# A change to a kernel

A Trainium2 kernel in raw Bass. Each change is traced through the code before it is run; then its result is given, and at the end why.

## The inputs

From the reference program:

~~~python
D_MODEL = 1024
BATCH = 1
SEQ = 256
DEPTH = 2
N_MEM = 256
EPS = 1e-6
MOBA_HEADS = 8
MOBA_HEAD_DIM = 64
MOBA_BLOCK = 256
MOBA_TOPK = 3
MOBA_Q_CHUNK = 64
A_WIDTH = MOBA_HEADS * MOBA_HEAD_DIM
POOL_WINDOWS = (2, 4, 8, 16)
POOL_GROUP = 128
POOL_WIDTH = POOL_GROUP * len(POOL_WINDOWS)
EV_IN = 3 * A_WIDTH + POOL_WIDTH
EV_MIX = A_WIDTH + POOL_WIDTH
SGU_GROUPS = 4
SGU_GROUP = 128
SGU_CHUNK = 128
SGU_WIDTH = SGU_GROUPS * SGU_GROUP
DN_HEADS = 4
DN_HEAD_DIM = 128
DN_WIDTH = DN_HEADS * DN_HEAD_DIM
DN_CONV = 4
DN_CHUNK = 64
OD_SPLITS = [2 * SGU_WIDTH, 2 * SGU_WIDTH + 3 * DN_WIDTH,
             2 * SGU_WIDTH + 4 * DN_WIDTH, 2 * SGU_WIDTH + 4 * DN_WIDTH + DN_HEADS]
OD_IN = 2 * SGU_WIDTH + 4 * DN_WIDTH + 2 * DN_HEADS
OD_MIX = SGU_WIDTH + DN_WIDTH
XATTN_HEADS = 4
XATTN_HEAD_DIM = D_MODEL // XATTN_HEADS
D_FF = 256 * ((8 * D_MODEL // 3 + 255) // 256)
FFN_CONV = 3
N_EVEN = (DEPTH + 1) // 2
N_ODD = DEPTH // 2
RET_HEADS = 4
RET_DK = 256
NSA_HD = 64
def setup_inputs(seed=0):
    out = dict(first_inputs(seed))
    for name, value in second_inputs(seed + 1).items():
        if name != "x":
            out[name + "_2"] = value
    return out
def setup_inputs(seed=0):
    import zlib
    import numpy as np
    out = dict(_drawn_inputs(seed))
    spreads = {}
    factors = {'mem_norm': 8.0,
     'norm_xattn': 8.0,
     'sgu_ln_g': 8.0,
     'sgu_ln_b': 8.0,
     'sgu_b': 6.03,
     'dn_norm_g': 6.533,
     'norm_mix_g_2': 5.153,
     'cmp_pos_k_2': 8.0,
     'cmp_pos_v_2': 8.0,
     'norm_ffn_g_2': 5.214,
     'norm_final_g_2': 5.466}
    for name, (base, spread) in spreads.items():
        noise = np.random.default_rng([zlib.crc32(name.encode()), seed]).standard_normal(out[name].shape)
        drawn = base * np.exp(spread * noise) if base else spread * noise
        out[name] = __import__('jax').numpy.asarray(drawn.astype(out[name].dtype))
    for name, factor in factors.items():
        out[name] = (out[name] * factor).astype(out[name].dtype)
    return out
~~~

## The kernel

This version passes the check below. Parts that the changes do not touch are left out, as marked.

~~~python
from contextlib import ExitStack
import math
import numpy as np
import concourse.bass as bass
from concourse import mybir
F32 = mybir.dt.float32
F32R = mybir.dt.float32r
ALU = mybir.AluOpType
ACT = mybir.ActivationFunctionType
AX = mybir.AxisListType
P = 128
SEQ = 256
TT = SEQ // P
D = 1024
KT = D // P
EPS = 1e-6
# ... lines 17 to 29 left out
CMP_LEN, CMP_STRIDE = 32, 16
N_CMP = (SEQ - CMP_LEN) // CMP_STRIDE + 1
# ... lines 32 to 38 left out
HELD = 4
# ... lines 40 to 49 left out
def constants():
# ... lines 51 to 61 left out
        for lo, hi, k0, q0 in ((0, 256, 0, 0), (256, 384, 128, 128)):
# ... lines 63 to 74 left out
    end = np.arange(N_CMP) * CMP_STRIDE + CMP_LEN - 1
# ... lines 76 to 110 left out
        self.full, self.empty = full, empty
        self.used = [0] * len(full)
        self.uses = {}
    def take(self, pe, key, b):
        n = self.used[b]
        assert key not in self.uses, key
        self.uses[key] = (b, n)
        self.used[b] += 1
        if n:
            pe.wait_ge(self.empty[b], n)
    def wait_full(self, eng, key):
        b, n = self.uses[key]
        eng.wait_ge(self.full[b], n + 1)
    def wait_emptied(self, eng, key):
        b, n = self.uses[key]
        eng.wait_ge(self.empty[b], n + 1)
class Steps:
    def __init__(self, sem, names):
        self.sem, self.names, self.marked = sem, names, 0
    def mark(self, name):
        assert self.names[self.marked % len(self.names)] == name, (name, self.names[self.marked % len(self.names)])
        self.marked += 1
        return self.sem, 1
    def after(self, name, i=0):
        return self.sem, i * len(self.names) + self.names.index(name) + 1
def build(nc, I, consts, out):
    ctx = ExitStack()
    with ctx:
# ... lines 139 to 145 left out
        x_hi = sb("x_hi", [P, KT, SEQ], F32R)
        x_lo = sb("x_lo", [P, KT, SEQ], F32R)
        w_hi = sb("w_hi", [P, HELD, PIECE], F32R)
        w_lo = sb("w_lo", [P, HELD, PIECE], F32R)
        xs = sb("xs", [P, TT, D])
        E = sb("E", [P, 4, 512])
        PT = sb("PT", [P, 2, 512])
        ident = sb("ident", [P, P])
# ... lines 154 to 169 left out
        nothing = sb("nothing", [P, P + PIECE], F32R)
        half = sb("half", [P, 8])
        stats = sb("stats", [P, 8, 6])
        mv = sb("mv", [P, 8, 2])
        small = sb("small", [P, 24, 8])
        wba = sb("wba", [P, KT, 8])
        dn_row = sb("dn_row", [P, 2, 4])
        dn_g = sb("dn_g", [P, P])
# ... lines 178 to 199 left out
        c_level, o = at(o, 6, P)
# ... lines 201 to 223 left out
        d_gate, o = at(o, TT, 512)
        d_cv, o = at(o, 12, SEQ)
# ... lines 226 to 228 left out
        d_kd, o = at(o, 8, P)
        d_A, o = at(o, 8, P)
        d_QK, o = at(o, 8, P)
        o_inv = o
        d_B, o = at(o, 8, P)
        d_U, o = at(o, 8, P)
        d_T, o = at(o, 8, P)
        d_X, o = at(o, 8, P)
        d_state, o = at(o, 4, P)
        assert o <= REGION, o
        d_zu, o2 = at(o_inv, TT, 512)
        d_zv, o2 = at(o2, TT, 512)
        d_lng, o2 = at(o2, 512)
        d_lnb, o2 = at(o2, 512)
        d_ws, o2 = at(o2, 4, P)
        d_wsT, o2 = at(o2, 4, P)
# ... lines 245 to 284 left out
        d_vn = d_cv[:, 8:12, :].rearrange("p a b -> p (a b)").rearrange("p (e n) -> p e n", e=2)
        d_wT, d_u = d_B, d_T
        onehot = [E[:, 0, :], E[:, 1, :]]
        gain_row = xnT[:, 0:4, :].rearrange("p a b -> p (a b)")
        bank = [ctx.enter_context(nc.psum_tensor(f"bank{b}", [P, 512], F32)) for b in range(8)]
        full = [sem(f"bank_full{b}") for b in range(8)]
        empty = [sem(f"bank_empty{b}") for b in range(8)]
# ... lines 292 to 297 left out
        mixed_hi_ready = sem("mixed_hi_ready")
# ... lines 299 to 325 left out
        sgu = sem("sgu_rstd")
        sgu_stats = sem("sgu_stats")
        dn_act = sem("dn_act_steps")
        dn_dve = sem("dn_dve_steps")
        dn_pool = sem("dn_pool_steps")
# ... lines 331 to 457 left out
        def before_norm(key):
# ... lines 459 to 461 left out
            last = {"x": "mix", "f": "xo" if L < 2 else "out"}[key[1]]
# ... lines 463 to 466 left out
                return lambda k: g_both[:, k:k + 1]
            name = {"m": "norm_mix", "x": "norm_xattn", "f": "norm_ffn"}[key[1]] + ("_g_2" if L >= 2 else "")
            r0 = ROWS[name][0] + 8 * (L % 2)
            return lambda k: vecs[:, r0 + k:r0 + k + 1]
        def turned_bank(key, k):
# ... lines 472 to 482 stand in the diff
        xs_table = PT[0:NSA_HEADS, 0, 0:3 * P]
        scratch = nc.dram_tensor("distance_table", (P, NSA_HEADS, 3 * P), F32, kind="Internal").ap()
        class Head:
            def __init__(self, key, seq, ring_at, **kw):
                self.key, self.seq, self.at, self.kw = key, seq, ring_at, kw
        def causal_block1():
            out = []
            for a in range(A_HEADS):
                out.append(Head(("A", a), a, a, cross=False, n_exp=a,
                                q=lambda t, a=a: e_qT[:, a // 2, t * P:(t + 1) * P],
                                k=lambda n, a=a: e_kz[:, a, 0:n], bias=c_causal, gate=None,
                                v=lambda j, a=a: e_vz[:, j, a // 2, (a % 2) * P:(a % 2 + 1) * P],
                                half=(a // 2) % 2, first=a % 2 == 0, last=a % 2 == 1,
# ... lines 496 to 503 left out
        def nsa_heads(i):
            out = []
            for a in range(NSA_HEADS):
                for b, (kk, vv) in enumerate(((n_ks, n_vs), (n_kw, n_vw))):
                    g, par, n = a // 8, a % 2, 2 * a + b
                    out.append(Head(("N", i, n), 16 + i * 32 + n, n, cross=False, n_exp=8 + i * 32 + n,
# ... lines 510 to 514 left out
                                    half=(a // 2) % 2, first=(a % 2 == 0 and b == 0), last=(a % 2 == 1 and b == 1),
# ... lines 516 to 520 left out
        def _(pe):
            mm, tr = nc.tensor.matmul, nc.tensor.transpose
            def unit_at(name):
                return wait_landed(pe, name), 2 * (index[name] % 2)
            x_parts = (x_hi, x_lo)
# ... lines 526 to 544 left out
            def split_channel_major(name, x_hi, x_lo, key=None, second_half=None):
                b0 = 2 * (index[name] % 2)
                for p in range(PIECES):
# ... lines 548 to 554 left out
                    if p == 2 and second_half:
                        second_half()
# ... lines 557 to 559 left out
                    for k in range(4):
# ... lines 561 to 563 left out
                        stop = kh == 1 and k == 3 and (c % 2 == 1 or name not in AFTER_NORM)
                        m = mm(out_, view(w_hi)[:, k, :], x_hi[:, 4 * kh + k, :], start=start, stop=False)
                        if k == 0:
                            m.then_inc(piece_started, 1)
                        mm(out_, view(w_hi)[:, k, :], x_lo[:, 4 * kh + k, :], start=False, stop=False)
# ... lines 569 to 575 stand in the diff
                for k in range(KT):
                    if k == 2 and second_half:
                        second_half()
                    if k == 4 and after:
                        after()
# ... lines 581 to 586 stand in the diff
                        m = mm(bank[b0 + t][:, :], hi, view(w_hi), start=k == 0, stop=False)
                        if t == 0:
                            m.then_inc(piece_started, 1)
                        mm(bank[b0 + t][:, :], hi, view(w_lo), start=False, stop=False)
                        m = mm(bank[b0 + t][:, :], lo, view(w_hi), start=False, stop=k == KT - 1)
                        if k == KT - 1:
                            m.then_inc(full[b0 + t], 1)
            def rows_projection(tag, n_units, x_hi, x_lo, tiles, ready, before_last=None):
# ... lines 595 to 597 left out
                for u in range(n_units):
                    name = f"{tag}{u}"
                    ready(u)
                    for p in range(pieces(name)):
# ... lines 602 to 607 left out
                        for t in range(TT):
                            b = 2 * t + n
                            hi, lo = x_hi[:, kt, t * P:(t + 1) * P], x_lo[:, kt, t * P:(t + 1) * P]
# ... lines 611 to 633 left out
            def token_major(name, xT, c0=0, n=512, width=512, finish=True, banks=None, **kw):
                if name in SPLIT:
                    return split_token_major(name, *xT, **kw)
                s, b0 = unit_at(name)
                w = ring[:, s, 0:KT * width].rearrange("p (k n) -> p k n", k=KT)
                for t in range(TT):
                    b = banks[t] if banks else b0 + t
                    B.take(pe, (name, "t", t), b)
                    for k in range(KT):
                        m = mm(bank[b][:, 0:n], xT[:, k, t * P:(t + 1) * P], w[:, k, c0:c0 + n],
                               start=k == 0, stop=k == KT - 1)
                    m.then_inc(full[b], 1)
                if finish:
                    unit_done()
# ... lines 648 to 691 left out
            def values(hd):
# ... lines 693 to 706 left out
                first = kw["first"]
                if kw["extra"] is not None:
# ... lines 709 to 712 left out
                    first = False
# ... lines 714 to 813 left out
            for g in range(SGU_G):
                m = tr(bank[5][:, g * P:(g + 1) * P], d_ws[:, g, :], ident[:, :])
# ... lines 816 to 821 left out
            m.then_inc(full[4], 1)
            token_major("odg", x_parts)
            def token_major_heads(n, c0, b0):
                for t in range(TT):
                    B.take(pe, (n, t), b0 + t)
# ... lines 827 to 832 stand in the diff
            B.wait_emptied(pe, "wsT")
            for t in range(TT):
                B.take(pe, ("sgu", t), 6 + t)
                for g in range(SGU_G):
                    m = mm(bank[6 + t][:, g * P:(g + 1) * P], d_wsT[:, g, :], d_zv[:, t, g * P:(g + 1) * P], start=True, stop=True)
                m.then_inc(full[6 + t], 1)
            pe.wait_ge(*DA.after("silu2"))
            token_major_heads("vN", 8, 2)
            pe.wait_ge(*DV.after("squares"))
# ... lines 842 to 847 left out
            pe.wait_ge(*DV.after("g"))
# ... lines 849 to 852 left out
            for n, src, step in (("rowa", d_U, "diag_a"), ("rowb", d_T, "diag_b")):
                pe.wait_ge(*DV.after(step))
# ... lines 855 to 858 left out
            for n, c0, b0 in (("kk", 4, 0), ("kq", 0, 2)):
                for t in range(TT):
                    B.take(pe, (n, t), b0 + t)
                    for a in range(4):
                        m = mm(bank[b0 + t][:, a * P:(a + 1) * P], d_cv[:, 4 + a, t * P:(t + 1) * P],
# ... lines 864 to 875 stand in the diff
                        m = mm(bank[4 + t][:, a * P:(a + 1) * P], d_B[:, c, :], d_U[:, c, :], start=True, stop=True)
# ... lines 877 to 894 stand in the diff
                    m = mm(bank[4 + t][:, a * P:(a + 1) * P], d_kb[:, c, :], d_U[:, c, :], start=True, stop=True)
                m.then_inc(full[4 + t], 1)
                B.take(pe, ("u", t), 6 + t)
                for a in range(4):
# ... lines 899 to 941 stand in the diff
                L = 2 + i
                key, ffn_key = f"{L}m", f"{L}f"
                channel_major(f"{L}qr0", x_parts, key=key, second_half=lambda: turn_h(key, 1))
                channel_major(f"{L}qr1", x_parts)
                spread_rstd(key)
                for j in range(2):
                    channel_major(f"{L}kr{j}", x_parts)
                for j in range(4):
                    token_major(f"{L}vr{j}", x_parts)
                pe.wait_ge(rotated, i * 8 + 8)
                for a in range(RET_HEADS):
                    b = 4 + a % 2
                    B.take(pe, ("rs", L, a), b)
                    for lo, hi, k0, q0 in ((0, 256, 0, 0), (256, 384, P, P)):
# ... lines 956 to 1069 left out
        def _(sp):
# ... lines 1071 to 1093 left out
            def load_constants():
                for dst, name in ((c_pool.rearrange("p a b c -> p (a b c)"), "pool"), (c_causal, "causal"), (c_cum, "cum"),
# ... lines 1096 to 1098 left out
                    sp.dma_start(dst, consts[:, c:c + w]).then_inc(const_loads, 16)
                c = CONST["level0"][0]
                sp.dma_start(c_level.rearrange("p a b -> p (a b)"), consts[:, c:c + 6 * P]).then_inc(const_loads, 16)
                sp.dma_start(e_poolw, I["pool_w"][0].rearrange("g c d -> c g d")).then_inc(const_loads, 16)
                sp.dma_start(wba[:, :, :], I["od_w_in"][0][:, 3072:3080].rearrange("(k p) n -> p k n", p=P)).then_inc(const_loads, 16)
                sp.dma_start(dn_row[:, 0, :], I["dn_dt_bias"].broadcast_to([P, 4])).then_inc(const_loads, 16)
                sp.dma_start(dn_row[:, 1, :], I["dn_a_log"].broadcast_to([P, 4])).then_inc(const_loads, 16)
                sp.dma_start(dn_g[:, :], I["dn_norm_g"].broadcast_to([P, P])).then_inc(const_loads, 16)
                assert CONST_LOADS == 16
            for n, (name, halves) in enumerate(units):
# ... lines 1109 to 1112 left out
                for dst, src in halves:
                    sp.dma_start(dst(n % RING), src).then_inc(landed[n % RING], 16)
# ... lines 1115 to 1120 left out
        def _(pool):
            tt, ts = nc.gpsimd.tensor_tensor, nc.gpsimd.tensor_scalar
# ... lines 1123 to 1126 left out
            def reciprocal_rms(key):
                pool.wait_ge(ms_ready, RMS.index(key) + 1)
                if key == "mem":
                    tt(rstd2[:, :], ms2[:, :], half[:, 0:2], ALU.pow).then_inc(rstd_ready, 1)
# ... lines 1131 to 1134 left out
                else:
                    tt(rstd[:, :], ms[:, :], half[:, 0:2], ALU.pow).then_inc(rstd_ready, 1)
            def remainders(*names, first=0, end=None):
                for name in names:
                    for p in range(first, end or pieces(name)):
                        pool.wait_ge(w_hi_ready, first_piece[name] + (p + 1))
                        src, view = piece_of(name, index[name] % RING, p)
                        tt(view(w_lo), src, view(w_hi), ALU.subtract).then_inc(w_lo_ready, 1)
# ... lines 1143 to 1154 left out
            def ffn(L):
                remainders(f"{L}up0")
                reciprocal_rms(f"{L}f")
                remainders(*[f"{L}up{j}" for j in range(1, FF_UNITS)], *[f"{L}down{j}" for j in range(DOWN_UNITS)])
            ffn(0)
            remainders("ozu")
            reciprocal_rms("1m")
            nc.gpsimd.memset(d_xp[:, :, 0:DN_CONV - 1], 0.0)
            nc.gpsimd.memset(d_state, 0.0).then_inc(*DP.mark("zero_xp"))
            remainders("ozv", "odq", "odk")
            pool.wait_ge(*SG.after("stats"))
            ts(mv[:, 0:2, 1], mv[:, 0:2, 1], EPS, None, ALU.add)
            pool.drain()
            tt(mv[:, 0:2, 1], mv[:, 0:2, 1], half[:, 0:2], ALU.pow).then_inc(*sgu_pool.mark("rstd"))
# ... lines 1169 to 1186 stand in the diff
            for i in range(2):
                L = 2 + i
                remainders(f"{L}qr0")
                if i == 0:
                    reciprocal_rms("leave")
                    remainders(f"{L}qr1")
                    reciprocal_rms(f"{L}m")
                else:
                    reciprocal_rms(f"{L}m")
                    remainders(f"{L}qr1")
                remainders(f"{L}kr0", f"{L}kr1", f"{L}vr0")
                remainders(f"{L}vr1", f"{L}vr2", f"{L}vr3", f"{L}gr0")
                for r in range(8):
# ... lines 1200 to 1206 left out
                    tt(mv[:, r:r + 1, 1], mv[:, r:r + 1, 1], half[:, 0:1], ALU.pow).then_inc(gn_rstd, 1)
# ... lines 1208 to 1223 left out
        def _(act):
            A = nc.scalar.activation
            def copy(o, i_, **kw):
                return A(o, i_, ACT.Copy, **kw)
            def round_weights(name, first=0, end=None):
                if name not in SPLIT:
                    return
                s = wait_landed(act, name)
                for p in range(first, end or pieces(name)):
                    if first_piece[name] or p >= HELD:
                        act.wait_ge(piece_started, first_piece[name] + (p - HELD + 2))
                    src, view = piece_of(name, s, p)
                    copy(view(w_hi), src).then_inc(w_hi_ready, 1)
            def mixed_high(*name):
                for t in range(TT):
                    for q in range(2):
                        B.wait_full(act, (*name, t, q))
                        copy(x_hi[:, 4 * q:4 * q + 4, t * P:(t + 1) * P],
                             bank[4 + 2 * t + q][:, :].rearrange("p (a b) -> p a b", a=4)).then_inc(mixed_hi_ready, 1)
            def high_x(key, ks):
                z, g = NORMS.index(key), gains(key)
                for k in ks:
                    half_key, src = turned_bank(key, k)
                    B.wait_full(act, half_key)
                    copy(x_hi[:, k, :], src, scale=g(k)).then_inc(x_hi_ready, 1)
# ... lines 1249 to 1263 left out
            def exps(hd):
                kw, r = hd.kw, hd.at % 4
                if kw["cross"]:
# ... lines 1267 to 1269 left out
                    A(E[:, r, SEQ:512], bank[b][:, SEQ:512], ACT.Exp, bias=nmax[:, r, 1:2],
                      accum_out=sums[:, r, 1:2]).then_inc(empty[b], 1)
                else:
                    B.wait_emptied(act, (hd.key, "S"))
                    A(E[:, r, 0:P], E[:, r, 0:P], ACT.Exp, bias=nmax[:, r, 0:1], scale=-1.0, accum_out=sums[:, r, 0:1])
                    A(E[:, r, P:384], E[:, r, P:384], ACT.Exp, bias=nmax[:, r, 1:2], scale=-1.0,
                      accum_out=sums[:, r, 1:2]).then_inc(exp_ready, 1)
# ... lines 1277 to 1322 left out
            def ffn_conv(L):
# ... lines 1324 to 1336 left out
                for j in range(FF_UNITS):
# ... lines 1338 to 1344 left out
                    A(bank[4 + j % 2][:, :], f_y[j % 2][:, 0:2, :].rearrange("p a b -> p (a b)"), ACT.Silu).then_inc(ff_act, 1)
# ... lines 1346 to 1350 left out
            def load_block2():
                act.dma_start(gain_row, I["final_norm"].rearrange("(o n) -> o n", o=1).broadcast_to([P, D])).then_inc(gain_loads, 16)
                for dst, name in ((c_cos, "cos"), (c_sin, "sin"), (c_decay.rearrange("p a b -> p (a b)"), "decay"),
                                  (c_cmp.rearrange("p a b -> p (a b)"), "cmpmask")):
                    c, w = CONST[name]
                    act.dma_start(dst, consts[:, c:c + w]).then_inc(block2_loads, 16)
# ... lines 1357 to 1364 left out
            act.dma_start(d_lng, I["sgu_ln_g"].broadcast_to([P, 512])).then_inc(params_loaded, 16)
            act.dma_start(d_lnb, I["sgu_ln_b"].broadcast_to([P, 512])).then_inc(params_loaded, 16)
# ... lines 1367 to 1371 left out
            def silu(j):
                act.wait_ge(*DV.after(f"conv{j}"))
                v = d_cv[:, 4 * j:4 * j + 4, :]
                A(v, v, ACT.Silu).then_inc(*DA.mark(f"silu{j}"))
# ... lines 1376 to 1385 left out
            m.then_inc(*DA.mark("beta"))
            act.wait_ge(*DV.after("shifted"))
            A(small[:, 1, :], small[:, 0, :], ACT.Abs).then_inc(*DA.mark("abs"))
# ... lines 1389 to 1392 left out
            A(small[:, 3, :], small[:, 2, :], ACT.Ln, bias=1.0).then_inc(*DA.mark("softplus"))
            B.wait_full(act, "gc")
            copy(small[:, 6:8, :].rearrange("p a b -> p (a b)"), bank[5][:, 0:16])
            A(small[:, 8:10, :].rearrange("p a b -> p (a b)"), bank[5][:, 16:32], ACT.Exp).then_inc(empty[5], 1)
            B.wait_emptied(act, "ss")
            A(small[:, 10:12, :].rearrange("p a b -> p (a b)"), small[:, 20:22, :].rearrange("p a b -> p (a b)"),
              ACT.Ln).then_inc(*DA.mark("rates"))
            act.wait_ge(*DV.after("logs"))
            A(small[:, 16:19, :].rearrange("p a b -> p (a b)"), small[:, 16:19, :].rearrange("p a b -> p (a b)"),
              ACT.Exp).then_inc(*DA.mark("factors"))
            act.wait_ge(*DV.after("shift_a"))
            for c in range(8):
                m = A(d_A[:, c, :], d_A[:, c, :], ACT.Exp, bias=small[:, 14, c:c + 1], scale=-1.0)
            m.then_inc(*DA.mark("decay_a"))
            act.wait_ge(*DV.after("shift_b"))
            for c in range(8):
                m = A(d_QK[:, c, :], d_QK[:, c, :], ACT.Exp, bias=small[:, 15, c:c + 1])
            m.then_inc(*DA.mark("decay_b"))
            eye = ident[:, :].rearrange("p (o n) -> p o n", o=1).broadcast_to([P, 8, P])
            for t in range(TT):
                B.wait_full(act, ("rowa", t))
# ... lines 1414 to 1428 stand in the diff
            for i in range(2):
                L = 2 + i
                first_unit(f"{L}qr0", f"{L}m")
                for name in ("qr1", "kr0", "kr1", "vr0"):
                    round_weights(f"{L}{name}")
# ... lines 1434 to 1438 left out
                def retention_high(a):
                    for t in range(TT):
                        B.wait_full(act, ("rT", L, a, t))
                        copy(rt_hi[:, 4 * a:4 * a + 4, t * P:(t + 1) * P],
# ... lines 1443 to 1471 left out
                for t in range(TT):
                    B.wait_full(act, (f"{L}kv_c", "t", t))
                    copy(n_vw[:, t, :, 64:P], bank[4 + t][:, 0:P].rearrange("p (a b) -> p a b", a=2), scale=rstd[:, t:t + 1])
                    A(n_gate[:, t, :], bank[4 + t][:, P:P + 48], ACT.Sigmoid, scale=rstd[:, t:t + 1]).then_inc(empty[4 + t], 1)
                round_weights(f"{L}qn0", 0, HELD - 1)
                act.wait_ge(*ND.after("x", i))
                for j in range(2):
                    B.wait_full(act, ("hid", L, j))
                    A(n_hid[j], bank[6][0:2 * N_CMP, 0:256], ACT.Gelu_apprx_tanh).then_inc(empty[6], 1)
# ... lines 1481 to 1495 left out
                A(n_pc[:, :, :, 0:N_CMP].rearrange("p t a n -> p (t a) n"), n_pc[:, :, :, 0:N_CMP].rearrange("p t a n -> p (t a) n"),
                  ACT.Exp).then_inc(*NA.mark("exp"))
# ... lines 1498 to 1522 left out
            act.dma_start(gain_row, I["norm_final_g_2"].rearrange("(o n) -> o n", o=1).broadcast_to([P, D])).then_inc(gain_loads, 16)
        @block.vector
        def _(dve):
            tt, ts, stt = nc.vector.tensor_tensor, nc.vector.tensor_scalar, nc.vector.scalar_tensor_tensor
            drain = nc.vector.drain
            def spread(v, *shape):
                return v.rearrange("p (n o) -> p n o", o=1).broadcast_to([v.shape[0], v.shape[1], shape[0]])
            def two(v):
                return v.rearrange("p (a n) -> p a n", a=1).broadcast_to([v.shape[0], 2, v.shape[1]])
            def mean_square(src, dst):
# ... lines 1533 to 1541 left out
                stt(dst, h_mv[:, :, 1], EPS, dst, ALU.add, ALU.add).then_inc(ms_ready, 1)
            def add_half(key, n):
                for t, k in enumerate(before_norm(key)[n]):
# ... lines 1545 to 1547 left out
                    tt(v, bank[b][:, :], v, ALU.add).then_inc(empty[b], 1)
            def low_x(key, ks):
                z, g = NORMS.index(key), gains(key)
                for k in ks:
                    half_key, src = turned_bank(key, k)
                    dve.wait_ge(x_hi_ready, KT * z + k + 1)
                    stt(x_lo[:, k, :], src, g(k), x_hi[:, k, :], ALU.mult, ALU.subtract).then_inc(empty[4 + k % 4], 1)
# ... lines 1555 to 1570 left out
            def evacuate_split(key, where):
                B.wait_full(dve, key)
                b = B.uses[key][0]
                hi, lo = x_hi[where], x_lo[where]
                src = bank[b][:, :].rearrange("p (a b) -> p a b", a=hi.shape[1])
                nc.vector.tensor_copy(hi, src)
                drain()
                tt(lo, src, hi, ALU.subtract).then_inc(empty[b], 1)
            def split_memory():
                drain()
                for q in range(2):
                    nc.vector.tensor_copy(mem_hi[:, 4 * q:4 * q + 4, :], memT[:, 4 * q:4 * q + 4, :])
                drain()
                for q in range(2):
                    m = tt(mem_lo[:, 4 * q:4 * q + 4, :], memT[:, 4 * q:4 * q + 4, :], mem_hi[:, 4 * q:4 * q + 4, :], ALU.subtract)
                m.then_inc(mem_split, 1)
            def evacuate_turned(*name, i=0):
                for t in range(TT):
                    for q in range(2):
                        B.wait_full(dve, (*name, t, q))
                        dve.wait_ge(mixed_hi_ready, 4 * i + 2 * t + q + 1)
                        v = np.s_[:, 4 * q:4 * q + 4, t * P:(t + 1) * P]
                        tt(x_lo[v], bank[4 + 2 * t + q][:, :].rearrange("p (a b) -> p a b", a=4), x_hi[v],
                           ALU.subtract).then_inc(empty[4 + 2 * t + q], 1)
            def finish():
                for n in range(2):
                    for t in range(TT):
                        B.wait_full(dve, ("3down", t, n))
                        v = h[:, t, n * 512:(n + 1) * 512]
                        tt(v, bank[2 * t + n][:, :], v, ALU.add).then_inc(empty[2 * t + n], 1)
# ... lines 1601 to 1604 left out
                for n in range(2):
                    for t in range(TT):
                        v = h[:, t, n * 512:(n + 1) * 512]
                        stt(v, v, rstd[:, t:t + 1], gain_row[:, n * 512:(n + 1) * 512], ALU.mult, ALU.mult).then_inc(h_done, 1)
# ... lines 1609 to 1644 left out
            def evacuate(key, dst):
# ... lines 1646 to 1650 left out
                nc.vector.tensor_copy(dst, src).then_inc(empty[b], 1)
            dve.wait_ge(first_loads, FIRST_LOADS * 16)
            def evacuate_scaled(key, dst, scale=1.0):
                b = B.uses[key][0]
                B.wait_full(dve, key)
                stt(dst, bank[b][:, :].rearrange("p (a b) -> p a b", a=2), scale, two(R_b[:, :]), ALU.mult, ALU.mult).then_inc(empty[b], 1)
# ... lines 1657 to 1670 left out
            for t in range(TT):
                ts(xs[:, t, :], i_mem[:, t, :], rstd2[:, t:t + 1], None, ALU.mult).then_inc(xs_ready, 1)
# ... lines 1673 to 1801 left out
            tt(d_wsT, bank[5][:, :].rearrange("p (a b) -> p a b", a=4),
               c_upper.rearrange("p (o n) -> p o n", o=1).broadcast_to([P, 4, P]), ALU.mult).then_inc(empty[5], 1)
# ... lines 1804 to 1810 left out
            m.then_inc(*DV.mark("vn"))
            B.wait_emptied(dve, ("ozu", "t", 1))
            b0 = ROWS["sgu_b"][0]
            for t in range(TT):
                B.wait_full(dve, ("sgu", t))
# ... lines 1816 to 1819 left out
            dve.wait_ge(*DA.after("silu1"))
            tt(d_sq, d_cv[:, 0:8, :], d_cv[:, 0:8, :], ALU.mult).then_inc(*DV.mark("squares"))
# ... lines 1822 to 1824 left out
            dve.wait_ge(*DA.after("beta"))
# ... lines 1826 to 1829 left out
            nc.vector.tensor_copy(small[:, 22, 0:1], small[:, 0, 0:1]).then_inc(*DV.mark("shifted"))
            dve.wait_ge(*DA.after("softplus"))
            stt(small[:, 4, :], small[:, 0, :], 0.0, small[:, 3, :], ALU.max, ALU.add)
            drain()
            stt(pair(4), pair(4), -1.0, small[:, 19:20, 0:4].broadcast_to([P, 2, 4]), ALU.mult, ALU.mult).then_inc(*DV.mark("g"))
            B.wait_full(dve, "ss")
            ts(small[:, 20:22, :].rearrange("p a b -> p (a b)"), bank[4][:, 0:16], EPS, None, ALU.add).then_inc(empty[4], 1)
            dve.wait_ge(*DA.after("rates"))
# ... lines 1838 to 1850 left out
            nc.vector.tensor_copy(small[:, 22, 0:1], small[:, 15, 0:1]).then_inc(*DV.mark("logs"))
            eye = ident[:, :].rearrange("p (o n) -> p o n", o=1).broadcast_to([P, 8, P])
            for dst, s, step in ((d_U, 12, "diag_a"), (d_T, 13, "diag_b")):
                tt(dst, eye, spread(S(s), P), ALU.mult).then_inc(*DV.mark(step))
            for dst, n, mask, op, step in ((d_A, "rowa", c_dmask, ALU.add, "shift_a"), (d_QK, "rowb", c_dmask_t, ALU.subtract, "shift_b")):
                for t in range(TT):
                    B.wait_full(dve, (n, t))
                    tt(dst[:, 4 * t:4 * t + 4, :], bank[6 + t][:, :].rearrange("p (a b) -> p a b", a=4),
                       mask.rearrange("p (o n) -> p o n", o=1).broadcast_to([P, 4, P]), op).then_inc(empty[6 + t], 1)
                drain()
                nc.vector.tensor_copy(small[:, 22, 0:1], small[:, 15, 0:1]).then_inc(*DV.mark(step))
            dve.wait_ge(*DA.after("factors"))
            tt(S(16), S(16), S(5), ALU.mult)
            drain()
            for t in range(TT):
# ... lines 1866 to 1868 left out
                tt(d_kd[:, 4 * t:4 * t + 4, :], src, spread(small[:, 17, 4 * t:4 * t + 4], P), ALU.mult).then_inc(empty[t], 1)
                B.wait_full(dve, ("vN", t))
                tt(d_vb[:, 4 * t:4 * t + 4, :], bank[2 + t][:, :].rearrange("p (a b) -> p a b", a=4),
                   spread(small[:, 5, 4 * t:4 * t + 4], P), ALU.mult).then_inc(empty[2 + t], 1)
            dve.wait_ge(*DA.after("decay_a"))
            for t in range(TT):
                B.wait_full(dve, ("kk", t))
                for a in range(4):
                    c = 4 * t + a
                    m = stt(d_A[:, c, :], bank[t][:, a * P:(a + 1) * P], small[:, 5, c:c + 1], d_A[:, c, :], ALU.mult, ALU.mult)
                m.then_inc(empty[t], 1)
            drain()
            nc.vector.tensor_copy(small[:, 22, 0:1], small[:, 15, 0:1]).then_inc(*DV.mark("A"))
            dve.wait_ge(*DA.after("decay_b"))
            for t in range(TT):
                B.wait_full(dve, ("kq", t))
                v = d_QK[:, 4 * t:4 * t + 4, :]
                tt(v, bank[2 + t][:, :].rearrange("p (a b) -> p a b", a=4), v, ALU.mult).then_inc(empty[2 + t], 1)
# ... lines 1887 to 1944 stand in the diff
            def leave_block1():
                dve.wait_ge(rstd_ready, RMS.index("leave") + 1)
                dve.wait_ge(gain_loads, 16)
                for t in range(TT):
                    for n in range(2):
                        v = h[:, t, n * 512:(n + 1) * 512]
                        stt(v, v, rstd[:, t:t + 1], gain_row[:, n * 512:(n + 1) * 512], ALU.mult, ALU.mult)
                drain()
                mean_square(h, ms2[:, :])
            for i in range(2):
# ... lines 1955 to 1964 left out
                for r in range(8):
# ... lines 1966 to 1969 left out
                    for n, table in enumerate((R_cos, R_sin)):
                        dst = E[:, 2 * (r % 2) + n, :].rearrange("p (a b) -> p a b", a=2)
# ... lines 1972 to 1974 left out
                    dst = (r_qT if r < 4 else r_kT)[:, 2 * (r % 4):2 * (r % 4) + 2, :]
# ... lines 1976 to 1978 left out
                    tt(dst[:, 1, :], xc[:, 1, :], xsn[:, 0, :], ALU.add).then_inc(rotated, 1)
# ... lines 1980 to 1983 left out
                def retention_low(a):
                    for t in range(TT):
# ... lines 1986 to 1988 left out
                        tt(rt_lo[where], bank[4 + t][:, :].rearrange("p (a b) -> p a b", a=4), rt_hi[where],
                           ALU.subtract).then_inc(empty[4 + t], 1)
                for a in range(RET_HEADS):
# ... lines 1992 to 1997 left out
                    for t, r, b, o in tiles:
# ... lines 1999 to 2001 left out
                        ts(o, bank[b][:, :], mv[:, r, 0:1], mv[:, r, 1:2], ALU.subtract, ALU.mult).then_inc(empty[b], 1)
# ... lines 2003 to 2131 left out
~~~

## The check

Each version is built for the chip and then run in the instruction-level simulator with its race detector on. The run must end, and the outputs must be finite and agree with the reference within bounds. A version can fail by a data race, a semaphore race, a deadlock, NaN or inf, wrong values, a read of memory that it has not written, or a refusal by the build. The simulator fills memory that was never written with NaN and refuses most reads of bytes that still belong to an earlier tile.

## Change 1, to the kernel above

~~~diff
--- before.py
+++ after.py
@@ -472,11 +472,10 @@
             return (key, "hT", k), bank[4 + k % 4][:, 0:SEQ]
         B = Banks(full, empty)
         sgu_pool = Steps(sgu, ["rstd"])
-        DA = Steps(dn_act, ["silu0", "silu1", "silu2", "beta", "abs", "softplus", "rates", "factors", "decay_a", "decay_b", "eye"])
+        DA = Steps(dn_act, ["silu0", "silu1", "silu2", "beta", "abs", "softplus", "rates", "factors", "decay_a", "decay_b", "eye", "osq0", "osq1"])
         DV = Steps(dn_dve, ["conv0", "conv1", "conv2", "vn", "squares", "shifted", "g", "logs", "diag_a", "diag_b",
-                            "shift_a", "shift_b", "A", "QK"] + [f"T{v}" for v in range(6)]
-                   + [f"{s}{c}" for c in range(4) for s in ("vnew", "state")] + ["osq", "d_out"])
-        DP = Steps(dn_pool, ["zero_xp", "zero_vn", "B0", "B1", "B2", "B3", "B4", "B5", "orstd"])
+                            "shift_a", "shift_b", "A", "QK", "o0", "d_out0", "o1", "d_out1"])
+        DP = Steps(dn_pool, ["zero_xp", "zero_vn", "gate"] + [f"B{v}{t}" for v in range(6) for t in range(TT)] + ["orstd0", "orstd1"])
         SG = Steps(sgu_stats, ["stats"])
         ND = Steps(nsa_dve, ["x", "cz", "pc"])
         NA = Steps(nsa_act, ["exp"])
@@ -569,7 +568,7 @@
                         m = mm(out_, view(w_lo)[:, k, :], x_hi[:, 4 * kh + k, :], start=False, stop=stop)
                     if c % 2 and kh:
                         m.then_inc(full[b], 1)
-            def split_token_major(name, x_hi, x_lo, key=None, second_half=None, after=None):
+            def split_token_major(name, x_hi, x_lo, key=None, second_half=None, after=None, made=None):
                 b0 = 2 * (index[name] % 2)
                 for t in range(TT):
                     B.take(pe, (name, "t", t), b0 + t)
@@ -581,6 +580,8 @@
                     split_piece(name, k)
                     if key:
                         x_ready(key, k)
+                    if made:
+                        B.wait_emptied(pe, made(k))
                     view = piece_of(name, 0, k)[1]
                     for t in range(TT):
                         hi, lo = x_hi[:, k, t * P:(t + 1) * P], x_lo[:, k, t * P:(t + 1) * P]
@@ -827,6 +828,14 @@
                     for a in range(4):
                         m = tr(bank[b0 + t][:, a * P:(a + 1) * P], d_cv[:, c0 + a, t * P:(t + 1) * P], ident[:, :])
                     m.then_inc(full[b0 + t], 1)
+            def turn_dmix(k0, banks):
+                for k, b in zip((k0, k0 + 1), banks):
+                    B.take(pe, ("dmixT", k), b)
+                    for t in range(TT):
+                        if k == 0:
+                            B.wait_emptied(pe, ("sgu", t))
+                        m = tr(bank[b][:, t * P:(t + 1) * P], xs[:, t, k * P:(k + 1) * P], ident[:, :])
+                    m.then_inc(full[b], 1)
             pe.wait_ge(*DA.after("silu1"))
             token_major_heads("kN", 4, 0)
             pe.wait_ge(*DV.after("vn"))
@@ -864,12 +873,12 @@
                                d_cv[:, c0 + a, t * P:(t + 1) * P], start=True, stop=True)
                     m.then_inc(full[b0 + t], 1)
             for v in range(6):
-                pe.wait_ge(*DP.after(f"B{v}"))
-                if v:
-                    pe.wait_ge(*DV.after(f"T{v - 1}"))
-                else:
-                    pe.wait_ge(*DA.after("eye"))
-                for t in range(TT):
+                for t in range(TT):
+                    pe.wait_ge(*DP.after(f"B{v}{t}"))
+                    if v:
+                        B.wait_emptied(pe, ("YT", v - 1, t))
+                    elif t == 0:
+                        pe.wait_ge(*DA.after("eye"))
                     B.take(pe, ("X", v, t), 4 + t)
                     for a in range(4):
                         c = 4 * t + a
@@ -877,18 +886,22 @@
                     m.then_inc(full[4 + t], 1)
                 for t in range(TT):
                     B.wait_emptied(pe, ("X", v, t))
+                    if v:
+                        B.wait_emptied(pe, ("Y", v - 1, t))
+                    B.take(pe, ("YT", v, t), 0 + t)
+                    for a in range(4):
+                        c = 4 * t + a
+                        m = mm(bank[t][:, a * P:(a + 1) * P], d_T[:, c, :], d_X[:, c, :], start=True, stop=True)
+                    m.then_inc(full[t], 1)
                     B.take(pe, ("Y", v, t), 6 + t)
                     for a in range(4):
                         c = 4 * t + a
                         m = mm(bank[6 + t][:, a * P:(a + 1) * P], d_X[:, c, :], d_T[:, c, :], start=True, stop=True)
                     m.then_inc(full[6 + t], 1)
-                    B.take(pe, ("YT", v, t), 0 + t)
-                    for a in range(4):
-                        c = 4 * t + a
-                        m = mm(bank[t][:, a * P:(a + 1) * P], d_T[:, c, :], d_X[:, c, :], start=True, stop=True)
-                    m.then_inc(full[t], 1)
-            pe.wait_ge(*DV.after("T5"))
-            for t in range(TT):
+                if v in (2, 3):
+                    turn_dmix(2 * (v - 2), (2, 3))
+            for t in range(TT):
+                B.wait_emptied(pe, ("YT", 5, t))
                 B.take(pe, ("wT", t), 4 + t)
                 for a in range(4):
                     c = 4 * t + a
@@ -899,43 +912,41 @@
                     c = 4 * t + a
                     m = mm(bank[6 + t][:, a * P:(a + 1) * P], d_U[:, c, :], d_vb[:, c, :], start=True, stop=True)
                 m.then_inc(full[6 + t], 1)
-            for t in range(TT):
-                B.wait_emptied(pe, ("wT", t))
             pe.wait_ge(*DV.after("QK"))
             for c in range(4):
                 t, e = c // 2, c % 2
                 if c:
-                    pe.wait_ge(*DV.after(f"state{c - 1}"))
-                B.take(pe, ("ws", c), 0)
+                    B.wait_emptied(pe, ("kv", c - 1))
+                if e == 0:
+                    B.wait_emptied(pe, ("wT", t))
+                B.take(pe, ("ws", c), 4)
                 for a in range(4):
-                    m = mm(bank[0][:, a * P:(a + 1) * P], d_wT[:, 4 * t + a, :], d_state[:, a, :], start=True, stop=True)
-                m.then_inc(full[0], 1)
-                B.take(pe, ("o1", c), 1)
+                    m = mm(bank[4][:, a * P:(a + 1) * P], d_wT[:, 4 * t + a, :], d_state[:, a, :], start=True, stop=True)
+                m.then_inc(full[4], 1)
+                B.take(pe, ("o1", c), 5)
                 for a in range(4):
-                    m = mm(bank[1][:, a * P:(a + 1) * P], d_cv[:, a, t * P:(t + 1) * P], d_state[:, a, :], start=True, stop=True)
-                m.then_inc(full[1], 1)
-                pe.wait_ge(*DV.after(f"vnew{c}"))
-                B.take(pe, ("kv", c), 3)
+                    m = mm(bank[5][:, a * P:(a + 1) * P], d_cv[:, a, t * P:(t + 1) * P], d_state[:, a, :], start=True, stop=True)
+                m.then_inc(full[5], 1)
+                B.wait_emptied(pe, ("ws", c))
+                B.take(pe, ("kv", c), 7)
                 for a in range(4):
-                    m = mm(bank[3][:, a * P:(a + 1) * P], d_kd[:, 4 * t + a, :], d_vn[:, e, a * P:(a + 1) * P], start=True, stop=True)
-                m.then_inc(full[3], 1)
-                B.take(pe, ("o2", c), 2)
+                    m = mm(bank[7][:, a * P:(a + 1) * P], d_kd[:, 4 * t + a, :], d_vn[:, e, a * P:(a + 1) * P], start=True, stop=True)
+                m.then_inc(full[7], 1)
+                B.take(pe, ("o2", c), 6)
                 for a in range(4):
-                    m = mm(bank[2][:, a * P:(a + 1) * P], d_QK[:, 4 * t + a, :], d_vn[:, e, a * P:(a + 1) * P], start=True, stop=True)
-                m.then_inc(full[2], 1)
-            pe.wait_ge(*DV.after("d_out"))
-            for t in range(TT):
-                for q in range(2):
-                    b = 4 + 2 * t + q
-                    B.take(pe, ("dmixT", t, q), b)
-                    for k in range(4):
-                        m = tr(bank[b][:, k * P:(k + 1) * P], xs[:, t, (4 * q + k) * P:(4 * q + k + 1) * P], ident[:, :])
-                    m.then_inc(full[b], 1)
-            for t in range(TT):
-                for q in range(2):
-                    B.wait_emptied(pe, ("dmixT", t, q))
-            for j in range(2):
-                token_major(f"1mix{j}", x_parts)
+                    m = mm(bank[6][:, a * P:(a + 1) * P], d_QK[:, 4 * t + a, :], d_vn[:, e, a * P:(a + 1) * P], start=True, stop=True)
+                m.then_inc(full[6], 1)
+            def turn_d_out():
+                for t in range(TT):
+                    pe.wait_ge(*DV.after(f"d_out{t}"))
+                    for k in range(4, 8):
+                        if t == 0:
+                            B.take(pe, ("dmixT", k), k)
+                        m = tr(bank[k][:, t * P:(t + 1) * P], xs[:, t, k * P:(k + 1) * P], ident[:, :])
+                        if t:
+                            m.then_inc(full[k], 1)
+            token_major("1mix0", x_parts, after=turn_d_out, made=lambda k: ("dmixT", k))
+            token_major("1mix1", x_parts)
             cross(1)
             ffn(1, f_hi, f_lo)
             for i in range(2):
@@ -1169,18 +1180,27 @@
             remainders("odv", "odg")
             B.wait_full(pool, ("vN", 1))
             nc.gpsimd.memset(d_vn.rearrange("p e n -> p (e n)"), 0.0).then_inc(*DP.mark("zero_vn"))
+            for t in range(TT):
+                B.wait_emptied(pool, ("odg", "t", t))
+                v = d_gate[:, t, :].rearrange("p (a b) -> p a b", a=4)
+                m = tt(v, v, dn_g[:, :].rearrange("p (o n) -> p o n", o=1).broadcast_to([P, 4, P]), ALU.mult)
+            m.then_inc(*DP.mark("gate"))
             pool.wait_ge(*DV.after("A"))
             for v in range(6):
-                if v:
-                    for t in range(TT):
+                for t in range(TT):
+                    if v:
                         B.wait_full(pool, ("X", v - 1, t))
-                m = tt(d_B, d_A, c_level[:, v:v + 1, :].broadcast_to([P, 8, P]), ALU.mult)
-                m.then_inc(*DP.mark(f"B{v}"))
-            pool.wait_ge(*DV.after("osq"))
-            ts(small[:, 22, :], small[:, 22, :], 1.0 / P, EPS, ALU.mult, ALU.add)
-            pool.drain()
-            tt(small[:, 22, :], small[:, 22, :], half[:, :], ALU.pow).then_inc(*DP.mark("orstd"))
-            remainders("1mix0", "1mix1", "1xkv0", "1xkv1", "1xkv2")
+                    w = np.s_[:, 4 * t:4 * t + 4, :]
+                    tt(d_B[w], d_A[w], c_level[:, v:v + 1, :].broadcast_to([P, 4, P]), ALU.mult).then_inc(*DP.mark(f"B{v}{t}"))
+            remainders("1mix0", end=HELD - 1)
+            for t in range(TT):
+                pool.wait_ge(*DA.after(f"osq{t}"))
+                w = np.s_[:, 22, 4 * t:4 * t + 4]
+                ts(small[w], small[w], 1.0 / P, EPS, ALU.mult, ALU.add)
+                pool.drain()
+                tt(small[w], small[w], half[:, 0:4], ALU.pow).then_inc(*DP.mark(f"orstd{t}"))
+            remainders("1mix0", first=HELD - 1)
+            remainders("1mix1", "1xkv0", "1xkv1", "1xkv2")
             reciprocal_rms("1x")
             remainders("1xkv3", "1xq0", "1xq1", "1xo0", "1xo1")
             ffn(1)
@@ -1414,15 +1434,28 @@
                 B.wait_full(act, ("rowb", t))
             copy(d_U, eye)
             copy(d_T, eye).then_inc(*DA.mark("eye"))
+            def high_dmix(ks):
+                for k in ks:
+                    B.wait_full(act, ("dmixT", k))
+                    b = B.uses[("dmixT", k)][0]
+                    copy(x_hi[:, k, :], bank[b][:, 0:SEQ]).then_inc(mixed_hi_ready, 1)
             for v in range(6):
                 for t in range(TT):
                     evacuate(("X", v, t), d_X[:, 4 * t:4 * t + 4, :])
+                if v in (3, 4):
+                    high_dmix((2 * (v - 3), 2 * (v - 3) + 1))
             for t in range(TT):
                 evacuate(("wT", t), d_wT[:, 4 * t:4 * t + 4, :])
                 evacuate(("u", t), d_u[:, 4 * t:4 * t + 4, :])
             round_weights("1mix0", 0, HELD - 1)
-            mixed_high("dmixT")
-            round_weights("1mix0", HELD - 1)
+            for t in range(TT):
+                act.wait_ge(*DV.after(f"o{t}"))
+                for a in range(4):
+                    m = A(d_A[:, 4 * t + a, :], xs[:, t, 512 + a * P:512 + (a + 1) * P], ACT.Square, accum_out=small[:, 22, 4 * t + a:4 * t + a + 1])
+                m.then_inc(*DA.mark(f"osq{t}"))
+            round_weights("1mix0", HELD - 1, HELD + 1)
+            high_dmix(range(4, 8))
+            round_weights("1mix0", HELD + 1)
             round_weights("1mix1")
             cross(1)
             ffn_conv(1)
@@ -1887,58 +1920,54 @@
             drain()
             nc.vector.tensor_copy(small[:, 22, 0:1], small[:, 15, 0:1]).then_inc(*DV.mark("QK"))
             dve.wait_ge(*DA.after("eye"))
+            def low_dmix(ks):
+                for k in ks:
+                    b = B.uses[("dmixT", k)][0]
+                    dve.wait_ge(mixed_hi_ready, k + 1)
+                    tt(x_lo[:, k, :], bank[b][:, 0:SEQ], x_hi[:, k, :], ALU.subtract).then_inc(empty[b], 1)
             for v in range(6):
                 for t in range(TT):
-                    B.wait_full(dve, ("Y", v, t))
-                    B.wait_full(dve, ("YT", v, t))
-                    for dst, b in ((d_T, 6 + t), (d_U, t)):
+                    for n, dst, b in (("YT", d_U, t), ("Y", d_T, 6 + t)):
+                        B.wait_full(dve, (n, v, t))
                         w = dst[:, 4 * t:4 * t + 4, :]
                         tt(w, w, bank[b][:, :].rearrange("p (a b) -> p a b", a=4), ALU.subtract).then_inc(empty[b], 1)
-                drain()
-                nc.vector.tensor_copy(small[:, 22, 0:1], small[:, 15, 0:1]).then_inc(*DV.mark(f"T{v}"))
+                if v in (3, 4):
+                    low_dmix((2 * (v - 3), 2 * (v - 3) + 1))
+                drain()
             dve.wait_ge(*DP.after("zero_vn"))
-            for t in range(TT):
-                B.wait_emptied(dve, ("u", t))
+            dve.wait_ge(*DP.after("gate"))
+            def d_out(t):
+                dve.wait_ge(*DP.after(f"orstd{t}"))
+                for a in range(4):
+                    o = xs[:, t, 512 + a * P:512 + (a + 1) * P]
+                    m = stt(o, o, small[:, 22, 4 * t + a:4 * t + a + 1], d_gate[:, t, a * P:(a + 1) * P], ALU.mult, ALU.mult)
+                m.then_inc(*DV.mark(f"d_out{t}"))
             for c in range(4):
                 t, e = c // 2, c % 2
                 lo, hi = 64 * e, 64 * e + 64
+                B.wait_emptied(dve, ("u", t))
                 B.wait_full(dve, ("ws", c))
-                tt(d_vn[lo:hi, e, :], d_u[lo:hi, 4 * t:4 * t + 4, :].rearrange("p a b -> p (a b)"), bank[0][lo:hi, :],
-                   ALU.subtract).then_inc(empty[0], 1)
-                drain()
-                nc.vector.tensor_copy(small[:, 22, 0:1], small[:, 15, 0:1]).then_inc(*DV.mark(f"vnew{c}"))
+                tt(d_vn[lo:hi, e, :], d_u[lo:hi, 4 * t:4 * t + 4, :].rearrange("p a b -> p (a b)"), bank[4][lo:hi, :],
+                   ALU.subtract).then_inc(empty[4], 1)
+                B.wait_full(dve, ("kv", c))
+                for a in range(4):
+                    m = stt(d_state[:, a, :], d_state[:, a, :], small[:, 8 + e, 4 * t + a:4 * t + a + 1], bank[7][:, a * P:(a + 1) * P],
+                            ALU.mult, ALU.add)
+                m.then_inc(empty[7], 1)
                 B.wait_full(dve, ("o1", c))
-                tt(d_state, d_state, spread(small[:, 8 + e, 4 * t:4 * t + 4], P), ALU.mult)
                 o = xs[lo:hi, t, 512:1024]
-                tt(o.rearrange("p (a b) -> p a b", a=4), bank[1][lo:hi, :].rearrange("p (a b) -> p a b", a=4),
-                   spread(small[lo:hi, 18, 4 * t:4 * t + 4], P), ALU.mult).then_inc(empty[1], 1)
-                drain()
-                B.wait_full(dve, ("kv", c))
-                tt(d_state, bank[3][:, :].rearrange("p (a b) -> p a b", a=4), d_state, ALU.add).then_inc(empty[3], 1)
-                drain()
-                nc.vector.tensor_copy(small[:, 22, 0:1], small[:, 15, 0:1]).then_inc(*DV.mark(f"state{c}"))
+                tt(o.rearrange("p (a b) -> p a b", a=4), bank[5][lo:hi, :].rearrange("p (a b) -> p a b", a=4),
+                   spread(small[lo:hi, 18, 4 * t:4 * t + 4], P), ALU.mult).then_inc(empty[5], 1)
+                drain()
                 B.wait_full(dve, ("o2", c))
-                tt(o, bank[2][lo:hi, :], o, ALU.add).then_inc(empty[2], 1)
-            drain()
-            for t in range(TT):
-                tt(d_A[:, 4 * t:4 * t + 4, :].rearrange("p a b -> p (a b)"), xs[:, t, 512:1024], xs[:, t, 512:1024], ALU.mult)
-            drain()
-            nc.vector.tensor_reduce(small[:, 22, :], d_A, AX.X, ALU.add).then_inc(*DV.mark("osq"))
-            gain = dn_g[:, :].rearrange("p (o n) -> p o n", o=1).broadcast_to([P, 4, P])
-            dve.wait_ge(*DP.after("orstd"))
-            for t in range(TT):
-                B.wait_emptied(dve, ("odg", "t", t))
-                o = xs[:, t, 512:1024].rearrange("p (a b) -> p a b", a=4)
-                tt(o, o, spread(small[:, 22, 4 * t:4 * t + 4], P), ALU.mult)
-            drain()
-            for t in range(TT):
-                o = xs[:, t, 512:1024].rearrange("p (a b) -> p a b", a=4)
-                tt(o, o, gain, ALU.mult)
-            drain()
-            for t in range(TT):
-                m = tt(xs[:, t, 512:1024], xs[:, t, 512:1024], d_gate[:, t, :], ALU.mult)
-            m.then_inc(*DV.mark("d_out"))
-            evacuate_turned("dmixT")
+                tt(o, bank[6][lo:hi, :], o, ALU.add).then_inc(empty[6], 1)
+                drain()
+                if e:
+                    nc.vector.tensor_copy(small[:, 23, 4 + t:5 + t], small[:, 23, 2:3]).then_inc(*DV.mark(f"o{t}"))
+                if c == 2:
+                    d_out(0)
+            d_out(1)
+            low_dmix(range(4, 8))
             split_memory()
             cross(1)
             ffn_conv(1)
~~~

### Trace

1. Hunks in order.
   - Steps: `DA` gains osq0/osq1. `DV` ends with o0, d_out0, o1, d_out1. `DP` becomes zero_xp, zero_vn, gate, B00..B51, orstd0, orstd1.
   - `split_token_major` gains `made`.
   - `turn_dmix` transposes xs columns 0:512 into banks 2 and 3.
   - The inversion loop is ordered per t, with YT before Y.
   - The recurrence moves to banks 4 (ws), 5 (o1), 7 (kv) and 6 (o2). `turn_d_out` uses banks 4..7.
   - Pool: gate times `dn_g`, B per half, orstd per t, split remainders.
   - ACT: `high_dmix`, Square with `accum_out` into small row 22, `1mix0` rounding in three parts.
   - DVE: `low_dmix`, fused state update, `d_out(t)`, markers in small row 23.

2. Do marks match the lists? DVE after QK: c=1 marks o0, c=2 calls `d_out(0)`, c=3 marks o1, then `d_out(1)`. This equals the list. Pool marks gate after zero_vn, then v outer and t inner, B00, B01, B10, as the comprehension gives. ACT marks eye, osq0, osq1. The builder's assert is met.

3. Inversion, v=0: PE waits B00 and eye, then X(0,0) into bank 4; B01, X(0,1) into bank 5. ACT evacuates into `d_X`. YT reads d_T and d_X into bank 0, Y into bank 6. For v=1, X(1,0) needs d_U from YT(0,0): `B.wait_emptied(pe, ("YT", v - 1, t))` closes it. YT(1,0) needs d_T from Y(0,0): the wait on `("Y", v - 1, t)` precedes it.
   - Can DVE overwrite d_U under a reader? X(v,t) was issued before YT(v,t), and the Trainium skill (TensorE: Matmul & The Clock Gate) states that MATMULs complete in program order, so full[t] covers it.
   - d_T is written only after Y is full, and both its readers are then complete.
   - Pool overwrites half t of d_B after full X(v-1,t), which covers its reader. Each v has a DVE `drain()` before the next update of the same bytes.

4. The last trip, v=5: DV T5 is gone. wT(t) reads d_U after YT(5,t) is emptied. ACT then writes u(t) into `d_u`, an alias of d_T. Can DVE's Y5 subtraction still be writing d_T? `B.take(pe, ("u", t), 6 + t)` waits until bank 6+t is emptied by that subtraction, so u cannot be full earlier. d_wT aliases d_B; its readers X(5,t) precede wT on PE. Closed.

5. `turn_dmix`: at v=2, k=0 goes to bank 2 and k=1 to bank 3, after kq was emptied. ACT copies them at v=3 after X(3,t), and DVE subtracts after its v=3 updates. At v=3 PE issues Y(3,1) first, then takes bank 2 for k=2, waiting for that DVE subtraction. DVE needs only Y/YT(3) and the ACT copy, whose X(3) is already issued. No cycle arises. k=2,3 drain at v=4 in the same way. xs columns 0:512 come from the sgu output: the waits on `("sgu", t)` and the later DV marks order them. x_hi is rewritten after dmixT is full, hence after earlier projections on PE.

6. mixed_hi_ready: the old evacuation counted 4, now 8; `low_dmix` waits k+1 for k=0..7 and ACT raises it in k order. Could a later `evacuate_turned(..., i=1)` pass early with thresholds 5..8? The printed retention path uses `rt_hi`/`retention_high`, and attention has `evacuate_split`. `dmixT` used i=0, so it was the first user; whether a later one exists lies in left-out lines. No printed line shows one.

7. Recurrence, c=0: bank 4 follows wT0, bank 5 follows wT1, bank 7 follows u1, bank 6 follows u0; all four are emptied by ACT. DVE writes d_vn[0:64,0] and increments empty[4]; PE waits for `("ws", c)` and then reads d_vn for kv. The zeroes in the other half come from zero_vn, awaited by DVE beforehand. DVE updates d_state after kv is full, so ws and o1, its readers, have completed. c=1 waits for kv0 emptied, raised on the a=3 update; the Trainium skill (PSUM) calls the VectorE queue strict FIFO.
   - Same-engine RAW on d_state from c to c+1: each c contains two drains after the update. o is written, drained, then added to o2.
   - c=2 rewrites d_vn[0:64,0] after ws2 is full, past o2(0) on PE. c=3 repeats c=1 with t=1.
   - The fused update has one PSUM input, a [P,1] fp32 scalar and an SBUF tensor; legal on VectorE.

8. Statistics: o0 is marked after a drain. ACT squares xs t=0 into d_A[0:4] and accumulates into small[22,0:4]. Pool's B5 reads of d_A came before X5, which ACT already saw full. DVE's old marker at small[22,0] ended with QK, before o0. Pool computes the power with a drain between its two instructions, then DVE's `d_out(0)` rewrites xs t=0. At c=2 DVE waits orstd0, which needs osq0 and remainders of pieces 0..2; those need ACT's rounding, issued before osq0. No part needs c=3.

9. The o marker reads `small[:, 23, 2:3]` and writes `small[:, 23, 4 + t:5 + t]`. Who wrote column 2 of row 23, and is column 4 or 5 live? The printed lines touch rows 0 to 22 only; the deciding lines are left out. This stays a risk, not a finding.

10. Gate: Pool reads d_gate after odg is emptied and `dn_g`. Does anything order Pool after dn_g's load? All 16 constant loads share one semaphore, so an earlier user of c_causal or c_pool needs its full count. Pool's wait on `SG.after("stats")` comes from DVE, so an order reaches it transitively if DVE used a constant before it. DVE waits gate before `d_out`. GpSimd operands are all SBUF.

11. The 1mix0 pipeline, HELD=4. ACT rounds pieces 0,1,2, then osq, then 3 (needs piece 0 started) and 4 (needs piece 1 started). PE runs pieces 0..3 with `made(0..3)` already emptied; piece 3 needs w_lo from Pool after orstd1. At k=4 `turn_d_out` runs before `made(4)`, so the key exists. It waits d_out0 and d_out1, neither of which needs mix0. ACT has piece 4 rounded, copies k=4..7, and DVE subtracts after `d_out(1)`. Piece 5 needs piece 2 started, already true. No cycle. Banks 4..7 were last used by ws, o1, o2, kv, all emptied by DVE; the open accumulation is in banks 0..3, so no first matmul clears its bits.

12. Weighing: every printed dependence replaced by the diff has a bank wait, a Steps wait, a wait on `mixed_hi_ready` or a drain covering the same bytes. The riskiest new overlap is ACT's u into d_T against DVE's Y5 update, closed by `B.take(pe, ("u", t), 6 + t)`. Two unprinted matters remain: the contents of small row 23, and other users of mixed_hi_ready. The forecast is a pass, with moderate confidence.

Verdict before the run: it passes the check (chance of passing: 74 in 100).

### Result

The version failed with a data race.

~~~text
PsumBankConflict: PSUM bank conflict (core 0): DVE READ(bank4) and the earlier Activation READ(bank4) both use PSUM bank 4, partitions 0-31, and nothing orders them: the earlier instruction is Activation instruction #1166 and engine DVE is only synchronized with Activation instructions through #1162.
Prior Instruction I-20056 : ACT Activation wait:S[bank_full4]>=64 out=[dt.float32r@x_hi_set:[[2048, 128], [256, 4], [1, 128]]] in=[dt.float32@bank4_set:[[512, 128], [1, 512]], 0, 1, 0] func=ActivationFunctionType.Copy  update:S[mixed_hi_ready]++1
Current Instruction I-23534 : DVE TensorTensor wait:S[mixed_hi_ready]>=5 out=[dt.float32r@x_lo_set:[[2048, 128], [256, 4], [1, 128]]] in=[dt.float32@bank4_set:[[512, 128], [1, 512]], dt.float32r@x_hi_set:[[2048, 128], [256, 4], [1, 128]]] op=AluOpType.subtract  update:S[bank_empty4]++1
~~~

## Trying a fix

Step 6 names it as a risk: the DVE subtraction's `mixed_hi_ready`>=5, the `i=1` threshold of `evacuate_turned`, is met by dmixT's eight increments, leaving DVE synchronized through Activation #1162, not the bank-4 copy #1166. Waits must count from 8; the shared formula serves every later caller, likely all with `i`>=1.

~~~diff
--- before.py
+++ after.py
@@ -1622,5 +1622,5 @@
                     for q in range(2):
                         B.wait_full(dve, (*name, t, q))
-                        dve.wait_ge(mixed_hi_ready, 4 * i + 2 * t + q + 1)
+                        dve.wait_ge(mixed_hi_ready, 4 * (i + 1) + 2 * t + q + 1)
                         v = np.s_[:, 4 * q:4 * q + 4, t * P:(t + 1) * P]
                         tt(x_lo[v], bank[4 + 2 * t + q][:, :].rearrange("p (a b) -> p a b", a=4), x_hi[v],
~~~

With `i=1` the four waits become 9 to 12. The eight increments of `high_dmix` plus the four of `mixed_high` reach exactly those values, so each subtraction follows its own copy and no wait exceeds the supply. An unprinted caller with `i=0` would now wait too high and could deadlock, but dmixT held that index before. A later fault hidden by this stop, such as one in row 23 of `small`, remains possible. Chance of passing: 88 in 100.

The patched version passed the check.

The pass bears out that the waits of the `i=1` call, now 9 to 12, match their copies. The patch cures the missing order and gives up no part of the change. That every later caller has `i`>=1 was a guess at left-out lines. The forecast's "would now wait too high" fits only an `i=0` call ahead of dmixT; one after it would find 5 to 8 already met. The default `i=0` is best removed. The patched version was not run on a chip.

## Why change 1 failed

A wait on a cumulative semaphore does not order against increments that come after those it counts; this follows from the code's counting. Before the change, `mixed_high("dmixT")` raised the semaphore 4 times, so a fifth increment could only be the next group's first copy. `B.wait_full` covers the PE transposes, not ACT's copy after them. On a chip, the Trainium skill (PSUM) reports that overlapping ScalarE and VectorE reads of one bank and quadrant raise `PSUM_COLLISION` and mostly return wrong data; DVE could also subtract an old `x_hi`.

The trace in hindsight. Step 6 asked the right question about thresholds 5 to 8, then dropped it with "No printed line shows one".

The printed helper points to the answer: in `def evacuate_turned(*name, i=0)` the term `4 * i` has a use only if some call passes a nonzero `i`. The removed `evacuate_turned("dmixT")` took i=0, and the diff keeps both helpers unchanged. That the retention path has its own helper and its own buffer, `rt_hi`, did not exclude another caller. Step 12 still listed the matter as open, yet forecast a pass.

The row 23 lines doubted in step 9 are the same in the patched version, so the check found no fault in them.

To carry over. When a change alters how many times a shared cumulative semaphore is raised, recompute every later absolute threshold on it. A kept helper with a group index such as `4 * i` is itself evidence of a later waiter.
